# A change to a kernel

A Trainium2 kernel in Tile. Each change is traced through the code before it is run; then its result is given, and at the end why.

## The inputs

From the reference program:

~~~python
D_MODEL = 1024
BATCH = 1
SEQ = 256
DEPTH = 2
BRANCH_WIDTH = 512
N_BRANCHES = 3
SWA_Q_HEADS = 8
SWA_KV_HEADS = 2
SWA_GROUP = SWA_Q_HEADS // SWA_KV_HEADS
SWA_HEAD_DIM = BRANCH_WIDTH // SWA_Q_HEADS
WINDOW = 128
N_BUCKETS = 32
MAX_DISTANCE = 128
CONV_CHANNELS = BRANCH_WIDTH
CONV_WIDTH = 31
MLA_HEADS = 8
MLA_Q_RANK = 256
MLA_KV_RANK = 128
MLA_NOPE_DIM = 64
MLA_ROPE_DIM = 32
MLA_V_DIM = BRANCH_WIDTH // MLA_HEADS
ROPE_THETA = 10000.0
Q_BLOCK = 128
D_FF = 4 * D_MODEL
EPS = 1e-6
NEG_INF = -1e30
IN_SPLIT_SIZES = (
    SWA_Q_HEADS * SWA_HEAD_DIM,
    SWA_KV_HEADS * SWA_HEAD_DIM,
    SWA_KV_HEADS * SWA_HEAD_DIM,
    2 * CONV_CHANNELS,
    MLA_Q_RANK,
    MLA_KV_RANK,
    MLA_ROPE_DIM,
    N_BRANCHES * D_MODEL,
)
IN_COLS = sum(IN_SPLIT_SIZES)
IN_SPLIT_POINTS = tuple(sum(IN_SPLIT_SIZES[: i + 1]) for i in range(len(IN_SPLIT_SIZES) - 1))
GRID_W = 64
CTX_LEN = 256
RET_HEADS = 4
RET_DK = 128
RET_DV = 128
RET_CHUNK = 128
NA_HEADS = 8
def setup_inputs(seed=0):
    out = dict(first_inputs(seed))
    for name, value in second_inputs(seed + 1).items():
        if name != "x":
            out[name + "_2"] = value
    return out
def setup_inputs(seed=0):
    import zlib
    import numpy as np
    out = dict(_drawn_inputs(seed))
    spreads = {}
    factors = {'swa_sinks': 7.705,
     'g_q_norm': 8.0,
     'g_kv_norm': 4.817,
     'b_dw': 2.871,
     'b_conv_ln': 5.753,
     'ctx_2': 3.421,
     'b_mod_2': 5.042,
     'ab_log_decay_2': 28.64,
     'ab_rpb_2': 64.0,
     'pool_scale_2': 5.812,
     'moe_b_r1_2': 40.706,
     'moe_b_r2_2': 46.406}
    for name, (base, spread) in spreads.items():
        noise = np.random.default_rng([zlib.crc32(name.encode()), seed]).standard_normal(out[name].shape)
        drawn = base * np.exp(spread * noise) if base else spread * noise
        out[name] = jnp.asarray(drawn.astype(out[name].dtype))
    for name, factor in factors.items():
        out[name] = (out[name] * factor).astype(out[name].dtype)
    return out
~~~

## The kernel

This version passes the check below. Parts that the changes do not touch are left out, as marked.

~~~python
import math
from contextlib import ExitStack
import numpy as np
import concourse.bass as bass
import concourse.tile as tile
from concourse import mybir
F32 = mybir.dt.float32
F32R = mybir.dt.float32r
BF16 = mybir.dt.bfloat16
I32 = mybir.dt.int32
AF = mybir.ActivationFunctionType
ALU = mybir.AluOpType
AX = mybir.AxisListType
# ... lines 14 to 16 left out
D = 1024
# ... lines 18 to 36 left out
    k2 = np.arange(256)[None, :]
# ... lines 38 to 49 left out
    k2 = np.arange(256)[None, :]
# ... lines 51 to 54 left out
    off, parts, o = {}, [], 0
# ... lines 56 to 58 left out
        off[n] = (o, a.shape[1])
# ... lines 60 to 63 left out
    off, o = {}, 0
    for n, w in items:
        off[n] = (o, w)
# ... lines 67 to 80 left out
ALPHA = 4 ** 0.25
# ... lines 82 to 147 left out
    w1 = np.asarray(i["moe_w_r1_2"])
    w2 = np.asarray(i["moe_w_r2_2"]).transpose(0, 2, 1, 3).reshape(2, D, 32)
# ... lines 150 to 152 left out
    pw = np.asarray(i["pool_w_2"])[0]
# ... lines 154 to 173 left out
PA_W = [("gmix", 16), ("gmlp", 16), ("gfin", 8), ("sink", 16), ("gq", 4), ("gkv", 2), ("taps", 248),
# ... lines 175 to 214 left out
class K:
# ... lines 216 to 218 left out
    def dump(self, name, ap):
        if name in self.dbg:
            self.nc.sync.dma_start(self.dbg[name], ap)
    def pool(self, st, name, bufs=1, **kw):
        return st.enter_context(self.tc.tile_pool(name=name, bufs=bufs, reuse_waits="tile", **kw))
    def const(self, pool, items, name, key, eng=None):
        off, a = pack(items)
# ... lines 226 to 230 left out
        hi = self.whp.tile([128, 2048], F32R, name="wh")
        nc.scalar.copy(hi, raw)
        lo = self.wlp.tile([128, 2048], F32R, name="wl")
        nc.vector.tensor_sub(lo, raw, hi.bitcast(F32))
        return hi, lo
    def load_w(self, src, split=True):
# ... lines 237 to 239 left out
    def mm3(self, ps, wh, wl, xh, xl, start, stop):
        nc = self.nc
        nc.tensor.matmul(ps, wh, xh, start=start, stop=False, skip_group_check=True)
        nc.tensor.matmul(ps, wh, xl, start=False, stop=False, skip_group_check=True)
        nc.tensor.matmul(ps, wl, xh, start=False, stop=stop, skip_group_check=True)
    def mmt(self):
        return self.pmm.tile([128, 2, 256], F32, name="mm")
    def smt(self):
        return self.psm.tile([128, 512], F32, name="sm")
    def proj(self, srcs, x, blocks=4, width=512, kh=4, banks=None, k0=0, last=True):
        banks = banks or [self.mmt() for _ in range(blocks // 2)]
        for s, src in enumerate(srcs):
# ... lines 252 to 264 left out
        for s, src in enumerate(srcs):
# ... lines 266 to 277 left out
    def b2(r, n=2):
        return r[:, None, :].to_broadcast([128, n, 256])
    def split_to(self, src, scale=None, hi=None, lo=None):
        nc = self.nc
        if scale is None:
            nc.scalar.copy(hi, src)
            nc.vector.tensor_sub(lo, src, hi.bitcast(F32))
        else:
            nc.scalar.mul(hi, src, scale)
            nc.vector.scalar_tensor_tensor(lo, src, scale, hi.bitcast(F32), op0=ALU.mult, op1=ALU.subtract)
# ... lines 288 to 292 left out
        for _ in range(iters):
# ... lines 294 to 297 left out
    def s256(self, name, bufs=1):
        return self.sp.tile([128, 256], F32, name=name, bufs=bufs)
# ... lines 300 to 302 left out
        self.pmod = self.pool(self.ctx, "pmod", 1, space=PSUM)
        self.psm = self.pool(self.ctx, "psm", 3, space=PSUM)
        self.pmd = self.pool(self.ctx, "pmd", 1, space=PSUM)
        self.xT = self.cp.tile([128, 8, 256], F32, name="xT")
# ... lines 307 to 309 left out
        self.ident, self.ones = ck("ident"), ck("ones")
    def open_ab(self):
        st = self.sab = ExitStack()
# ... lines 313 to 315 left out
        self.hp = self.pool(st, "hp", 1)
        self.sp = self.pool(st, "sp", 1)
# ... lines 318 to 320 left out
        st = self.sa = ExitStack()
# ... lines 322 to 326 left out
    def a4(self, name, tag, bufs, shape=(128, 4, 256), dt=F32):
# ... lines 328 to 361 left out
        st = ExitStack()
# ... lines 363 to 404 left out
            oh = tp.tile([128, 4, 512], BF16, name="oh", bufs=2)
# ... lines 406 to 424 left out
        hi = self.hp.tile([128, 8, 256], F32R, name="xgh")
        lo = self.hp.tile([128, 8, 256], F32R, name="xgl")
# ... lines 427 to 434 left out
        ps = self.smt()
# ... lines 436 to 446 left out
    def layer_a(self, l):
# ... lines 448 to 456 left out
        C, P = self.C, self.P
# ... lines 458 to 462 left out
        nc.scalar.activation(ug, ug, AF.Tanh, scale=0.5)
# ... lines 464 to 470 left out
        ps = self.smt()
# ... lines 472 to 483 left out
        ps = self.proj([t["wcq"][l]], xg, blocks=2, width=256, kh=8)[0]
# ... lines 485 to 487 left out
        for b, ps in enumerate(banks):
# ... lines 489 to 532 left out
        for _ in mods:
            pass
        zh = self.hp.tile([128, 8, 256], F32R, name="xgh")
        zl = self.hp.tile([128, 8, 256], F32R, name="xgl")
# ... lines 537 to 549 left out
        live = set(range(len(gens)))
# ... lines 551 to 562 left out
        mx, nm, den, rd, es = sm8("mx"), sm8("nm"), sm8("den"), sm8("rd"), sm8("es")
# ... lines 564 to 601 left out
        yh, yl = self.ytile("yah"), self.ytile("yal")
# ... lines 603 to 606 left out
            yps = self.pmd.tile([128, 512], F32, name="md")
# ... lines 608 to 627 left out
        sq = self.ring("sqc", (128, 3, 256))
        nc.scalar.activation(sq, cc, AF.Square)
        ps = self.smt()
# ... lines 631 to 638 left out
        for hp in range(4):
# ... lines 640 to 658 left out
        for hp in range(4):
# ... lines 660 to 669 left out
        yh, yl = self.ytile("ych"), self.ytile("ycl")
# ... lines 671 to 673 left out
            yps = self.pmd.tile([128, 4, 128], F32, name="md")
# ... lines 675 to 690 left out
        acc = self.a4("cacc", "cacc", 1)
# ... lines 692 to 704 left out
        ps = self.smt()
        for c in range(4):
            nc.tensor.matmul(ps[:, 0:256], self.ones, acc[:, c, :], start=(c == 0), stop=(c == 3))
        mu = self.s256("mr")
        nc.vector.tensor_scalar(mu, ps[:, 0:256], 1.0 / 512, None, op0=ALU.mult)
        nc.vector.tensor_sub(acc, acc, self.b2(mu, 4))
        sq = self.ring("csq")
        nc.scalar.activation(sq, acc, AF.Square)
        ps = self.smt()
# ... lines 714 to 723 left out
        nc.scalar.activation(sq, acc, AF.Tanh, scale=0.5)
        nc.vector.scalar_tensor_tensor(acc, sq, 1.0, acc, op0=ALU.add, op1=ALU.mult)
        yh, yl = self.ytile("ybh"), self.ytile("ybl")
        self.split_to(acc, 0.5, hi=yh, lo=yl)
# ... lines 728 to 731 left out
        acc = [self.smt() for _ in range(3)] + [self.pmd.tile([128, 512], F32, name="md")]
# ... lines 733 to 754 left out
        ps = self.mmt()
# ... lines 756 to 777 left out
        nc.scalar.activation(sg, cv, AF.Tanh, scale=0.5)
        nc.vector.scalar_tensor_tensor(sg, sg, 1.0, cv, op0=ALU.add, op1=ALU.mult)
        sc = self.cp.tile([128, 8, 32], F32, name="sc32")
# ... lines 781 to 788 left out
            ps = self.pmod.tile([128, 512], F32, name="mod")
# ... lines 790 to 797 left out
            pt = self.pmod.tile([128, 512], F32, name="mod")
# ... lines 799 to 812 left out
        st = self.sbx = ExitStack()
# ... lines 814 to 866 left out
    def ctx_part(self):
# ... lines 868 to 873 left out
        src = lambda c: [t["wab"][c, h] for h in range(2)]
        kc, vc, kd = (self.n4(n, (128, 2, 512)) for n in ("kc", "vc", "kd"))
        for b, ps in enumerate(self.rows_proj(src(0), x)):
            nc.vector.tensor_copy(kc[:, b, :], ps)
        for b, ps in enumerate(self.rows_proj(src(1), x)):
            nc.vector.tensor_copy(vc[:, b, :], ps)
        wd = self.sp.tile([128, 2, 2, 4], F32, name="cdec")
# ... lines 881 to 887 left out
        for d in range(2):
# ... lines 889 to 891 left out
            for h in range(4):
                for b in range(2):
                    nc.tensor.matmul(ps[:, h * 128:(h + 1) * 128], kd[:, b, h * 128:(h + 1) * 128],
                                     vc[:, b, h * 128:(h + 1) * 128], start=(b == 0), stop=(b == 1),
                                     skip_group_check=True)
            nc.scalar.copy(self.St[:, d].rearrange("p h e -> p (h e)"), ps)
        self.nkc = self.pb.tile([128, 4, 256], F32, name="nkc")
        for b, ps in enumerate(self.proj(src(2), x)):
            nc.vector.tensor_copy(self.nkc[:, 2 * b:2 * b + 2, :], ps)
        self.nvc = self.pb.tile([128, 2, 512], F32, name="nvc")
        for b, ps in enumerate(self.rows_proj(src(3), x)):
            nc.vector.tensor_copy(self.nvc[:, b, :], ps)
    def rope_x(self, banks, dst, tab):
        nc = self.nc
        c, s = self.CB(tab + "c"), self.CB(tab + "s")
        for b, ps in enumerate(banks):
            o = dst[:, 2 * b:2 * b + 2, :]
            tmp = self.mp()
# ... lines 910 to 913 left out
    def mixer(self):
        nc, t = self.nc, self.t
        m = self.mc[0]
        hi = self.hp.tile([128, 8, 256], F32R, name="xgh")
        lo = self.hp.tile([128, 8, 256], F32R, name="xgl")
        x = lambda part, k: (hi, lo)[part][:, k, :]
        self.modulated(lambda k: self.xT[:, k, :], m[:, 0:8], m[:, 8:16], lambda k: x(0, k), lambda k: x(1, k))
        nc.vector.tensor_scalar(self.xT, self.xT, ALPHA, None, op0=ALU.mult)
        src = lambda c: [t["wab"][c, h] for h in range(2)]
        nqT = self.n4("nqT")
        for b, ps in enumerate(self.proj(src(6), x)):
            nc.vector.tensor_copy(nqT[:, 2 * b:2 * b + 2, :], ps)
        nkT = self.n4("nkT")
        for b, ps in enumerate(self.proj(src(2), x)):
            nc.vector.tensor_copy(nkT[:, 2 * b:2 * b + 2, :], ps)
        nv = self.n4("nv", (128, 2, 512))
        for b, ps in enumerate(self.rows_proj(src(3), x)):
# ... lines 931 to 934 left out
        def g_ret():
            rq, rk = self.n4("rq"), self.n4("rk")
            rv, rg = self.n4("rv", (128, 2, 512)), self.n4("rg", (128, 2, 512))
            self.rope_x(self.proj(src(4), x), rq, "q")
            yield
            self.rope_x(self.proj(src(0), x), rk, "k")
            yield
            for b, ps in enumerate(self.rows_proj(src(1), x)):
                nc.vector.tensor_copy(rv[:, b, :], ps)
            yield
            for b, ps in enumerate(self.rows_proj(src(5), x)):
                tg = self.mp((128, 512))
                nc.scalar.activation(tg, ps, AF.Tanh, scale=0.5)
                nc.vector.scalar_tensor_tensor(rg[:, b, :], tg, 1.0, ps, op0=ALU.add, op1=ALU.mult)
            yield
            out["ret"] = yield from self.retention(rq, rk, rv, rg)
        self.weave([(g_na(), 18), (g_ret(), 12), (iter(()), 1)])
        for c in range(2):
            banks = None
            for s, key in ((1, "na"), (0, "ret")):
                y = out[key]
                banks = self.proj([t["wabo"][c, s]], lambda part, k: y[part][:, k, :], banks=banks, k0=4 * (1 - s),
                                  last=(s == 0))
            for b in range(4):
# ... lines 959 to 987 stand in the diff
        yh, yl = yt("nah"), yt("nal")
        s8 = lambda n: self.sp.tile([128, 8], F32, name=n, bufs=2)
        for blk in range(2):
            yps = self.pmd.tile([128, 4, 128], F32, name="md")
            den, mx, nm, rd = s8("den"), s8("mx"), s8("nm"), s8("rd")
            for h in range(8):
                pr = slice((h % 2) * 64, (h % 2) * 64 + 64)
                hc = slice(h, h + 1)
                q = nqT[pr, h // 2, blk * 128:(blk + 1) * 128]
                ps = self.smt()
                nc.tensor.matmul(ps[:, 0:256], q, nkT[pr, h // 2, :], start=True, stop=True)
                nc.tensor.matmul(ps[:, 256:512], q, self.nkc[pr, h // 2, :], start=True, stop=True)
                P = self.ptp.tile([128, 512], F32, name="nP", tag="PT")
# ... lines 1001 to 1003 left out
                nc.vector.tensor_reduce(mx[:, hc], P, axis=AX.X, op=ALU.max)
                nc.vector.tensor_scalar(nm[:, hc], mx[:, hc], -1.0, None, op0=ALU.mult)
                nc.scalar.activation(P, P, AF.Exp, bias=nm[:, hc], accum_out=den[:, hc])
                nc.vector.reciprocal(rd[:, hc], den[:, hc])
                nc.vector.tensor_scalar(P, P, rd[:, hc], None, op0=ALU.mult)
                pt = self.smt()
                for kt in range(4):
                    nc.tensor.transpose(pt[:, kt * 128:(kt + 1) * 128], P[:, kt * 128:(kt + 1) * 128], self.ident)
                sb = self.pb.tile([128, 4, 128], F32, name="nPT", bufs=2)
                nc.scalar.copy(sb.rearrange("p a b -> p (a b)"), pt)
                for kt in range(4):
                    v = nv[:, kt, h * 64:(h + 1) * 64] if kt < 2 else self.nvc[:, kt - 2, h * 64:(h + 1) * 64]
                    nc.tensor.matmul(yps[pr, h // 2, :], v, sb[:, kt, :], start=(kt == 0), stop=(kt == 3),
                                     skip_group_check=True)
                yield
            sl = slice(blk * 128, (blk + 1) * 128)
            self.split_to(yps, hi=yh[:, :, sl], lo=yl[:, :, sl])
        return yh, yl
    def retention(self, rq, rk, rv, rg):
        nc, CB = self.nc, self.CB
        o, sq = self.n4("oret", (128, 2, 512)), self.n4("gsq", (128, 2, 512))
        ops = [self.mmt().rearrange("p a b -> p (a b)") for _ in range(2)]
        for h in range(4):
# ... lines 1027 to 1031 left out
            for d in range(2):
                nc.scalar.activation(qd[:, d, :], CB("qpos")[:, d * 256:(d + 1) * 256], AF.Exp,
                                     scale=self.lg[:, d * 4 + h:d * 4 + h + 1])
            nc.vector.tensor_mul(qd, qd, self.b2(rq[:, h, :]))
            for b in range(2):
                tk = slice(b * 128, (b + 1) * 128)
                out = ops[b][:, h * 128:(h + 1) * 128]
                for j in range(2):
                    nc.tensor.matmul(out, att[:, j, tk], rv[:, j, h * 128:(h + 1) * 128], start=(j == 0), stop=False,
                                     skip_group_check=True)
                for d in range(2):
                    nc.tensor.matmul(out, qd[:, d, tk], self.St[:, d, h, :], start=False, stop=(d == 1),
                                     skip_group_check=True)
            yield
        mu, va, r = (self.sp.tile([128, 8], F32, name=n) for n in ("gmu", "gva", "gr"))
        for b in range(2):
            nc.scalar.copy(o[:, b, :], ops[b])
        o8 = o.rearrange("p b (h e) -> p (b h) e", h=4)
        nc.vector.tensor_reduce(mu, o8, axis=AX.X, op=ALU.add)
        nc.vector.tensor_scalar(mu, mu, 1.0 / 128, None, op0=ALU.mult)
        nc.vector.tensor_sub(o8, o8, mu[:, :, None].to_broadcast([128, 8, 128]))
        nc.scalar.activation(sq, o, AF.Square)
        nc.vector.tensor_reduce(va, sq.rearrange("p b (h e) -> p (b h) e", h=4), axis=AX.X, op=ALU.add)
# ... lines 1055 to 1057 left out
        nc.vector.tensor_mul(o8, o8, r[:, :, None].to_broadcast([128, 8, 128]))
        nc.vector.scalar_tensor_tensor(o, o, 0.5, rg, op0=ALU.mult, op1=ALU.mult)
        yh, yl = self.n4("rth", dt=F32R), self.n4("rtl", dt=F32R)
        for b in range(2):
            ps = self.smt().rearrange("p (a b) -> p a b", a=4)
            for h in range(4):
                nc.tensor.transpose(ps[:, h, :], o[:, b, h * 128:(h + 1) * 128], self.ident)
            sl = slice(b * 128, (b + 1) * 128)
            self.split_to(ps, hi=yh[:, :, sl], lo=yl[:, :, sl])
        return yh, yl
    def pool_prep(self):
        nc, t = self.nc, self.t
        self.plh = self.trp.tile([128, 4, 512], F32R, name="plwh", tag="trl")
        self.pll = []
        for g in range(4):
            raw = self.hdp.tile([128, 512], F32, name="plw", tag="hT")
            nc.gpsimd.dma_start(raw, t["poolw"][:, g * 512:(g + 1) * 512])
# ... lines 1075 to 1100 stand in the diff
            for s in range(g):
                w = 2 ** s
                n = self.hdp.tile([128, 2, 272], F32, name="pls", tag="th")
                nc.vector.tensor_add(n[:, :, lo + w:hi - w], b[:, :, lo:hi - 2 * w], b[:, :, lo + 2 * w:hi])
# ... lines 1105 to 1132 stand in the diff
        for b in range(2):
# ... lines 1134 to 1237 stand in the diff
                    k = k2 * 2 + kk
# ... lines 1239 to 1265 stand in the diff
                        nc.tensor.matmul(ps[e * 64:(e + 1) * 64, :], x[:, k, c0:c0 + 64],
                                         wts[l, p][j][e][k // 4][:, (k % 4) * 512:(k % 4 + 1) * 512], start=(k == 0),
                                         stop=(k == 7), skip_group_check=True)
                outs.append(ps)
            g, u = outs
            th = self.hdp.tile([128, 512], F32, name="th")
            hd = self.hdp.tile([128, 512], F32, name="hd")
            nc.scalar.activation(th, g, AF.Tanh, scale=0.5)
            V.scalar_tensor_tensor(th, th, 1.0, g, op0=ALU.add, op1=ALU.mult)
            V.scalar_tensor_tensor(hd.rearrange("p (k a) -> p a k", k=4), th.rearrange("p (a k) -> p a k", k=4), 0.5,
# ... lines 1276 to 1288 stand in the diff
                        nc.tensor.matmul(ps[e * 64:(e + 1) * 64, :], hT[:, k, e * 64:(e + 1) * 64],
                                         wts[l, p][2][e][k // 2][:, o:o + 512], start=(k == 0), stop=(k == 3),
# ... lines 1291 to 1297 stand in the diff
                    o = acc[dd // 2][:, dd % 2, :]
                    nc.tensor.matmul(o, yh[:, cs], sct[p], start=(p == 0 and dd % 2 == 0), stop=False, skip_group_check=True)
# ... lines 1300 to 1312 stand in the diff
                                   op0=ALU.mult, op1=ALU.add)
    def loads(self, l, p):
        t = self.t
        def load(src, k):
            w = []
            v = src.rearrange("(p k) c -> p k c", k=k)
            for h in range(2):
                wt = self.mwp.tile([128, 2048], F32, name="mw")
                self.nc.sync.dma_start(wt.rearrange("p (k c) -> p k c", k=k // 2), v[:, h * k // 2:(h + 1) * k // 2, :])
                w.append(wt)
            return w
        self.wts[l, p] = [[load(t[n][l, 2 * p + e], k) for e in range(2)] for n, k in (("wg", 8), ("wu", 8), ("wdn2", 4))]
    def open_mw(self):
        st = self.smw = ExitStack()
        self.mwp = self.pool(st, "mwp", 12, side="right")
        self.wts = {}
    def open_c(self):
        st = self.sc = ExitStack()
        pc = self.pool(st, "pc")
        self.CC = self.const(pc, consts_c(), "cc", "cC", self.nc.gpsimd)
        self.wr = pc.tile([128, 2, 8, 36], F32, name="wr")
# ... lines 1334 to 1388 stand in the diff
        po, pw = offsets(PA_W)
        pa = self.cp.tile([128, pw], F32, name="ppa")
        nc.scalar.dma_start(pa, t["pA"])
        bo, bw = offsets(PB_W)
        pb = self.cp.tile([128, bw], F32, name="ppb")
        nc.gpsimd.dma_start(pb, t["pB"])
        self.P = lambda n: pa[:, po[n][0]:po[n][0] + po[n][1]]
        self.PB = lambda n: pb[:, bo[n][0]:bo[n][0] + bo[n][1]]
        self.mc = [self.cp.tile([128, 48], F32, name="mc0"), self.cp.tile([128, 48], F32, name="mc1")]
        self.mctx = self.cp.tile([128, 16], F32, name="mctx")
    def run(self, out):
        nc = self.nc
        self.params()
        self.setup()
        self.open_ab()
        for l in range(2):
            self.layer_a(l)
# ... lines 1406 to 1411 stand in the diff
                                           op0=ALU.mult, op1=ALU.mult)
        self.dump("xf", self.xT)
        self.ctx_part()
        self.mixer()
# ... lines 1416 to 1436 stand in the diff
def build(tc, t, out):
    with ExitStack() as ctx:
        k = K(tc, ctx, t)
        k.run(out)
# ... lines 1441 to 1454 left out
~~~

## The check

Each version is built for the chip and then run in the instruction-level simulator with its race detector on. The run must end, and the outputs must be finite and agree with the reference within bounds. A version can fail by a data race, a semaphore race, a deadlock, NaN or inf, wrong values, a read of memory that it has not written, or a refusal by the build. The simulator fills memory that was never written with NaN and refuses most reads of bytes that still belong to an earlier tile. Tile gives a tile its slot at its first write; tiles of one tag take their slots in the order in which the code first writes them, while other ready work may be reordered; a deadlock over slots is found when the kernel is built.

## Change 1, to the kernel above

~~~diff
--- before.py
+++ after.py
@@ -959,29 +959,60 @@
                 kk = c * 4 + b
                 nc.vector.scalar_tensor_tensor(self.xT[:, kk, :], banks[b // 2][:, b % 2, :], m[:, 16 + kk:17 + kk],
                                                self.xT[:, kk, :], op0=ALU.mult, op1=ALU.add)
-    def post_norm(self, i, j):
+    def affines(self):
+        nc = self.nc
+        g, b = self.PB("lng"), self.PB("lnb")
+        self.aff = {}
+        for i, j, m, o in ((0, 0, 0, 24), (0, 1, 1, 0), (1, 0, 1, 24)):
+            c = (i * 2 + j) * 8
+            gs, bs = g[:, c:c + 8], b[:, c:c + 8]
+            sh, sc = self.mc[m][:, o:o + 8], self.mc[m][:, o + 8:o + 16]
+            t = self.cp.tile([128, 4, 8], F32, name=f"aff{i}{j}")
+            nc.vector.tensor_scalar(t[:, 0, :], gs, ALPHA, None, op0=ALU.mult)
+            nc.vector.tensor_scalar(t[:, 1, :], bs, ALPHA, None, op0=ALU.mult)
+            nc.vector.tensor_mul(t[:, 2, :], gs, sc)
+            nc.vector.tensor_mul(t[:, 3, :], bs, sc)
+            nc.vector.tensor_add(t[:, 3, :], t[:, 3, :], sh)
+            self.aff[i, j] = t
+    def post_norm(self, i, j, mod=None, out=None):
         nc, ha = self.nc, self.xT
         ps = self.smt()
         for k in range(8):
             nc.tensor.matmul(ps[:, 0:256], self.ones, ha[:, k, :], start=(k == 0), stop=(k == 7))
-        mu = self.s256("mr")
-        nc.vector.tensor_scalar(mu, ps[:, 0:256], 1.0 / D, None, op0=ALU.mult)
-        ps = self.smt()
+        ps2 = self.smt()
         for h in range(4):
             sl = slice(2 * h, 2 * h + 2)
-            nc.vector.tensor_sub(ha[:, sl, :], ha[:, sl, :], self.b2(mu))
+            nc.vector.scalar_tensor_tensor(ha[:, sl, :], self.b2(ps[:, 0:256]), -1.0 / D, ha[:, sl, :], op0=ALU.mult,
+                                           op1=ALU.add)
             sq = self.mp()
             nc.scalar.activation(sq, ha[:, sl, :], AF.Square)
             for k in range(2):
-                nc.tensor.matmul(ps[:, 0:256], self.ones, sq[:, k, :], start=(h + k == 0), stop=(h == 3 and k == 1))
+                nc.tensor.matmul(ps2[:, 0:256], self.ones, sq[:, k, :], start=(h + k == 0), stop=(h == 3 and k == 1))
         r, v = self.s256("mr"), self.s256("v")
-        nc.vector.tensor_scalar(v, ps[:, 0:256], 1.0 / D, 1e-5, op0=ALU.mult, op1=ALU.add)
+        nc.vector.tensor_scalar(v, ps2[:, 0:256], 1.0 / D, 1e-5, op0=ALU.mult, op1=ALU.add)
         self.rsqrt(r, v, 256)
-        g, b = self.PB("lng"), self.PB("lnb")
+        if mod is None:
+            g, b = self.PB("lng"), self.PB("lnb")
+            for k in range(8):
+                c = (i * 2 + j) * 8 + k
+                nc.vector.scalar_tensor_tensor(ha[:, k, :], ha[:, k, :], g[:, c:c + 1], r, op0=ALU.mult, op1=ALU.mult)
+                nc.scalar.activation(ha[:, k, :], ha[:, k, :], AF.Identity, bias=b[:, c:c + 1])
+                if k % 2:
+                    eng = nc.sync if k % 4 == 1 else nc.gpsimd
+                    eng.dma_start(out[:, k - 1:k + 1, :], ha[:, k - 1:k + 1, :])
+            return
+        a = self.aff[i, j]
+        for h in range(4):
+            sl = slice(2 * h, 2 * h + 2)
+            nc.vector.tensor_mul(ha[:, sl, :], ha[:, sl, :], self.b2(r))
+            for k in (2 * h, 2 * h + 1):
+                if k % 2:
+                    nc.scalar.activation(mod(k), ha[:, k, :], AF.Identity, bias=a[:, 3, k:k + 1], scale=a[:, 2, k:k + 1])
+                else:
+                    nc.vector.tensor_scalar(mod(k), ha[:, k, :], a[:, 2, k:k + 1], a[:, 3, k:k + 1], op0=ALU.mult,
+                                            op1=ALU.add)
         for k in range(8):
-            c = (i * 2 + j) * 8 + k
-            nc.vector.scalar_tensor_tensor(ha[:, k, :], ha[:, k, :], g[:, c:c + 1], r, op0=ALU.mult, op1=ALU.mult)
-            nc.scalar.activation(ha[:, k, :], ha[:, k, :], AF.Identity, bias=b[:, c:c + 1])
+            nc.scalar.activation(ha[:, k, :], ha[:, k, :], AF.Identity, bias=a[:, 1, k:k + 1], scale=a[:, 0, k:k + 1])
     def na(self, nqT, nkT, nv):
         nc = self.nc
         yt = lambda n: self.pb.tile([128, 4, 256], F32R, name=n, tag="nay", bufs=2)
@@ -1075,26 +1106,23 @@
             lo = self.yp.tile([128, 512], F32R, name="plwl", tag="yh" if g < 2 else "yl")
             self.split_to(raw, hi=self.plh[:, g, :], lo=lo)
             self.pll.append(lo)
-        self.prc = self.scp.tile([128, 4, 256], F32, name="prc", tag="prc", bufs=1)
-        nc.gpsimd.dma_start(self.prc.rearrange("p g t -> p (g t)"), t["cP"])
+        self.prc = self.xs()[:, 0:4, :]
+        nc.gpsimd.dma_start(self.prc, t["cP"].rearrange("p (g t) -> p g t", g=4))
         self.pls2 = self.sp.tile([128, 8], F32, name="pls2")
         nc.vector.tensor_mul(self.pls2, self.PB("psc"), self.mc[1][:, 16:24])
+        self.plp = []
+        for g in range(4):
+            hp = self.hdp.tile([128, 2, 272], F32, name="plp", bufs=4)
+            nc.gpsimd.memset(hp[:, :, 0:8], 0.0)
+            nc.gpsimd.memset(hp[:, :, 264:272], 0.0)
+            self.plp.append(hp)
     def pool_mixer(self):
         nc, ha = self.nc, self.xT
-        m = self.mc[1]
-        hp = self.dmp.tile([128, 8, 272], F32, name="plp", tag="Dm")
-        nc.gpsimd.memset(hp[:, :, 0:8], 0.0)
-        nc.gpsimd.memset(hp[:, :, 264:272], 0.0)
         zh = self.trp.tile([128, 8, 256], F32R, name="plzh", tag="trh")
         zl = self.xsp.tile([128, 8, 256], F32R, name="plzl", tag="xs")
-        wt = lambda g, k, b: (self.plh[:, g, k * 256 + b * 128:k * 256 + b * 128 + 128],
-                              self.pll[g][:, k * 256 + b * 128:k * 256 + b * 128 + 128])
         for g in range(4):
             gs = slice(2 * g, 2 * g + 2)
-            for k in (2 * g, 2 * g + 1):
-                nc.vector.tensor_scalar(hp[:, k, 8:264], ha[:, k, :], m[:, 8 + k:9 + k], m[:, k:k + 1], op0=ALU.mult,
-                                        op1=ALU.add)
-            a = hp[:, gs, :]
+            a = self.plp[g]
             b = self.hdp.tile([128, 2, 272], F32, name="pls", tag="th")
             nc.vector.tensor_add(b[:, :, 1:272], a[:, :, 0:271], a[:, :, 1:272])
             lo, hi = 1, 272
@@ -1105,28 +1133,25 @@
                 lo, hi, b = lo + w, hi - w, n
             z = self.hdp.tile([128, 2, 256], F32, name="plz", tag="hd")
             nc.vector.tensor_mul(z, b[:, :, 8:264], self.prc[:, g, None, :].to_broadcast([128, 2, 256]))
-            nc.vector.tensor_sub(z, z, hp[:, gs, 8:264])
+            nc.vector.tensor_sub(z, z, a[:, :, 8:264])
             self.split_to(z, hi=zh[:, gs, :], lo=zl[:, gs, :])
             ps = self.mmt()
             for b in range(2):
                 for k in range(2):
-                    wh, wl = wt(g, k, b)
-                    self.mm3(ps[:, b, :], wh, wl, zh[:, 2 * g + k, :], zl[:, 2 * g + k, :], start=(k == 0 and b == 0),
-                             stop=(k == 1))
-            nc.vector.tensor_scalar(ha[:, gs, :], ha[:, gs, :], ALPHA, None, op0=ALU.mult)
+                    cs = slice(k * 256 + b * 128, k * 256 + b * 128 + 128)
+                    self.mm3(ps[:, b, :], self.plh[:, g, cs], self.pll[g][:, cs], zh[:, 2 * g + k, :], zl[:, 2 * g + k, :],
+                             start=(k == 0 and b == 0), stop=(k == 1))
             for b in range(2):
                 kk = 2 * g + b
                 nc.vector.scalar_tensor_tensor(ha[:, kk, :], ps[:, b, :], self.pls2[:, kk:kk + 1], ha[:, kk, :],
                                                op0=ALU.mult, op1=ALU.add)
-    def moe(self, l):
+    def xs(self):
+        return self.xsp.tile([128, 8, 256], F32, name="xs")
+    def moe(self, l, tT):
         nc, t, CC, tc = self.nc, self.t, self.CC, self.tc
+        V = nc.vector
         m = self.mc[l]
-        xs = lambda: self.xsp.tile([128, 8, 256], F32, name="xs")
-        tT = xs()
-        for k in range(8):
-            nc.vector.tensor_scalar(tT[:, k, :], self.xT[:, k, :], m[:, 32 + k:33 + k], m[:, 24 + k:25 + k], op0=ALU.mult,
-                                    op1=ALU.add)
-        nc.vector.tensor_scalar(self.xT, self.xT, ALPHA, None, op0=ALU.mult)
+        flat = lambda ps: ps.rearrange("p a b -> p (a b)")
         lgt = self.sp.tile([128, 2, 36], F32, name="lgt")
         ps = self.mmt()
         wr = self.wr[:, l]
@@ -1134,104 +1159,90 @@
             for k in range(8):
                 nc.tensor.matmul(ps[:, b, 0:36], tT[:, k, b * 128:(b + 1) * 128], wr[:, k, :], start=(k == 0), stop=(k == 7))
         br = self.PB("br")[:, l * 36:(l + 1) * 36]
-        nc.vector.tensor_add(lgt, ps[:, :, 0:36], br[:, None, :].to_broadcast([128, 2, 36]))
+        V.tensor_add(lgt, ps[:, :, 0:36], br[:, None, :].to_broadcast([128, 2, 36]))
+        sm = lambda name, n: self.sp.tile([128, 2, n], F32, name=name)
+        bc = lambda a, n: a.to_broadcast([128, 2, n])
+        iota = CC("iota")[:, None, :]
+        def first_max(x, n, name):
+            mx, oh, ix, mi = sm(name + "m", 1), sm(name + "o", n), sm("ix", 32)[:, :, 0:n], sm("mi", 1)
+            V.tensor_reduce(mx, x, axis=AX.X, op=ALU.max)
+            V.tensor_tensor(oh, x, bc(mx, n), op=ALU.is_ge)
+            V.scalar_tensor_tensor(ix, oh, -64.0, bc(iota[:, :, 0:n], n), op0=ALU.mult, op1=ALU.add)
+            V.tensor_reduce(mi, ix, axis=AX.X, op=ALU.min)
+            V.tensor_tensor(oh, ix, bc(mi, n), op=ALU.is_equal)
+            return mx, oh
+        gm, og = first_max(lgt[:, :, 0:4], 4, "g")
+        off = sm("off", 4)
+        V.tensor_scalar(off, og, -1.0, 1.0e38, op0=ALU.add, op1=ALU.mult)
+        le = sm("le", 32)
+        for b in range(2):
+            V.tensor_tensor(le[:, b].rearrange("p (g e) -> p g e", g=4), lgt[:, b, 4:36].rearrange("p (g e) -> p g e", g=4),
+                            off[:, b, :, None].to_broadcast([128, 4, 8]), op=ALU.add)
+        v1, o1 = first_max(le, 32, "a")
+        V.scalar_tensor_tensor(le, o1, -3.0e38, le, op0=ALU.mult, op1=ALU.add)
+        v2, o2 = first_max(le, 32, "b")
+        A = sm("selA", 32)
+        V.tensor_add(A, o1, o2)
+        ps = flat(self.mmt())
+        nc.tensor.matmul(ps[:, 0:32], CC("tri"), A[:, 0], start=True, stop=True)
+        nc.tensor.matmul(ps[:, 32:64], CC("tri"), A[:, 1], start=True, stop=False)
+        nc.tensor.matmul(ps[:, 32:64], self.ones, A[:, 0], start=False, stop=True)
+        nc.tensor.matmul(ps[:, 64:96], self.ones, A[:, 0], start=True, stop=False)
+        nc.tensor.matmul(ps[:, 64:96], self.ones, A[:, 1], start=False, stop=True)
+        pos = sm("pos", 32)
+        V.tensor_scalar(pos, A, -1.0, 1000.0, op0=ALU.add, op1=ALU.mult)
+        V.tensor_add(pos, pos, ps[:, 0:64].rearrange("p (b e) -> p b e", b=2))
+        dms = [None] * 8
+        def dispatch(q):
+            d = self.dmp.tile([128, 2, 4, 64], F32R, name="Dm")
+            for b in range(2):
+                V.tensor_tensor(d[:, b], CC("iota")[:, None, 0:64].to_broadcast([128, 4, 64]),
+                                pos[:, b, 4 * q:4 * q + 4, None].to_broadcast([128, 4, 64]), op=ALU.is_equal)
+            dms[q] = d
+        dispatch(0)
         trh = self.trp.tile([128, 2, 1024], F32R, name="trh")
         trl = self.trp.tile([128, 2, 1024], F32R, name="trl")
         for b in range(2):
             for c in range(2):
-                ps = self.mmt().rearrange("p a b -> p (a b)")
+                pr = flat(self.mmt())
                 for k in range(4):
-                    nc.tensor.transpose(ps[:, k * 128:(k + 1) * 128], tT[:, c * 4 + k, b * 128:(b + 1) * 128], self.ident)
-                iv = ps.rearrange("p (a k) -> p k a", k=8)
+                    nc.tensor.transpose(pr[:, k * 128:(k + 1) * 128], tT[:, c * 4 + k, b * 128:(b + 1) * 128], self.ident)
+                iv = pr.rearrange("p (a k) -> p k a", k=8)
                 oh = trh[:, b].rearrange("p (k a) -> p k a", k=8)[:, :, c * 64:(c + 1) * 64]
                 ol = trl[:, b].rearrange("p (k a) -> p k a", k=8)[:, :, c * 64:(c + 1) * 64]
                 nc.scalar.copy(oh, iv)
-                nc.vector.tensor_sub(ol, iv, oh.bitcast(F32))
-        V = nc.vector
-        sm = lambda name, n: self.sp.tile([128, 2, n], F32, name=name)
-        bc = lambda a, n: a.to_broadcast([128, 2, n])
-        i8 = CC("iota")[:, None, 0:8]
-        lgg, lge = lgt[:, :, 0:4], lgt[:, :, 4:36]
-        def first_max(x, n, name):
-            mx, oh, ix, mi = sm(name + "m", 1), sm(name + "o", n), sm(name + "i", n), sm(name + "j", 1)
-            V.tensor_reduce(mx, x, axis=AX.X, op=ALU.max)
-            V.tensor_tensor(oh, x, bc(mx, n), op=ALU.is_ge)
-            V.scalar_tensor_tensor(ix, oh, -64.0, bc(i8[:, :, 0:n], n), op0=ALU.mult, op1=ALU.add)
-            V.tensor_reduce(mi, ix, axis=AX.X, op=ALU.min)
-            V.tensor_tensor(oh, ix, bc(mi, n), op=ALU.is_equal)
-            return mx, oh
-        gm, og = first_max(lgg, 4, "g")
-        ge = sm("ge", 4)
-        V.tensor_sub(ge, lgg, bc(gm, 4))
+                V.tensor_sub(ol, iv, oh.bitcast(F32))
+        ge, gs, w1, w2 = sm("ge", 4), sm("gs", 1), sm("w1", 1), sm("w2", 1)
+        V.tensor_sub(ge, lgt[:, :, 0:4], bc(gm, 4))
         nc.scalar.activation(ge, ge, AF.Exp)
-        gs = sm("gs", 1)
         V.tensor_reduce(gs, ge, axis=AX.X, op=ALU.add)
         V.reciprocal(gs, gs)
-        le, tmp = sm("le", 8), sm("let", 8)
-        V.tensor_mul(le, lge[:, :, 0:8], bc(og[:, :, 0:1], 8))
-        for g in range(1, 4):
-            V.tensor_mul(tmp, lge[:, :, g * 8:g * 8 + 8], bc(og[:, :, g:g + 1], 8))
-            V.tensor_add(le, le, tmp)
-        v1, o1 = first_max(le, 8, "a")
-        le2 = sm("le2", 8)
-        V.scalar_tensor_tensor(le2, o1, -3.0e38, le, op0=ALU.mult, op1=ALU.add)
-        v2, o2 = first_max(le2, 8, "b")
-        w2, w1 = sm("w2", 1), sm("w1", 1)
         V.tensor_sub(w2, v2, v1)
         nc.scalar.activation(w2, w2, AF.Exp)
         V.tensor_scalar(w1, w2, 1.0, None, op0=ALU.add)
         V.reciprocal(w1, w1)
         V.tensor_mul(w1, w1, gs)
         V.tensor_mul(w2, w2, w1)
-        sel8, wt8 = sm("sel8", 8), sm("wt8", 8)
-        V.tensor_add(sel8, o1, o2)
-        V.tensor_mul(wt8, o1, bc(w1, 8))
-        V.tensor_mul(tmp, o2, bc(w2, 8))
-        V.tensor_add(wt8, wt8, tmp)
-        A, comb = self.sp.tile([128, 2, 32], F32, name="selA"), self.sp.tile([128, 2, 32], F32, name="comb")
-        for b in range(2):
-            ob = og[:, b, :, None].to_broadcast([128, 4, 8])
-            V.tensor_mul(A[:, b].rearrange("p (g e) -> p g e", g=4), sel8[:, b, None, :].to_broadcast([128, 4, 8]), ob)
-            V.tensor_mul(comb[:, b].rearrange("p (g e) -> p g e", g=4), wt8[:, b, None, :].to_broadcast([128, 4, 8]), ob)
-        ps = self.mmt().rearrange("p a b -> p (a b)")
-        nc.tensor.matmul(ps[:, 0:32], CC("tri"), A[:, 0], start=True, stop=True)
-        nc.tensor.matmul(ps[:, 32:64], CC("tri"), A[:, 1], start=True, stop=False)
-        nc.tensor.matmul(ps[:, 32:64], self.ones, A[:, 0], start=False, stop=True)
-        nc.tensor.matmul(ps[:, 64:96], self.ones, A[:, 0], start=True, stop=False)
-        nc.tensor.matmul(ps[:, 64:96], self.ones, A[:, 1], start=False, stop=True)
-        pos = self.sp.tile([128, 2, 32], F32, name="pos")
-        V.tensor_scalar(pos, A, -1.0, 1000.0, op0=ALU.add, op1=ALU.mult)
-        V.tensor_add(pos, pos, ps[:, 0:64].rearrange("p (b e) -> p b e", b=2))
+        comb = sm("comb", 32)
+        V.tensor_mul(comb, o1, bc(w1, 32))
+        V.tensor_mul(o2, o2, bc(w2, 32))
+        V.tensor_add(comb, comb, o2)
+        ov = sm("ov", 32)
+        V.scalar_tensor_tensor(ov, pos, 63.5, comb, op0=ALU.is_ge, op1=ALU.mult)
         cnt = self.sp.tile([128, 1], F32, name="cnt")
         V.tensor_reduce(cnt, ps[:, 64:96], axis=AX.X, op=ALU.max)
         cnti = self.sp.tile([128, 1], I32, name="cnti")
         V.tensor_copy(cnti, cnt)
-        Dm = self.dmp.tile([128, 2, 32, 64], F32R, name="Dm")
-        for b in range(2):
-            V.tensor_tensor(Dm[:, b], CC("iota")[:, None, 0:64].to_broadcast([128, 32, 64]),
-                            pos[:, b, :, None].to_broadcast([128, 32, 64]), op=ALU.is_equal)
-        self.dump(f"comb{l}", comb)
-        ov = self.sp.tile([128, 2, 32], F32, name="ov")
-        V.scalar_tensor_tensor(ov, pos, 63.5, comb, op0=ALU.is_ge, op1=ALU.mult)
-        rv = nc.values_load(cnti[0:1, 0:1], min_val=0, max_val=256)
-        with tc.If(rv > 64):
-            self.overflow(l, ov, tT)
         acc = [self.smt() for _ in range(3)] + [self.pmd.tile([128, 512], F32, name="md")]
         acc = [a.rearrange("p (a b) -> p a b", a=2) for a in acc]
-        Df = Dm.bitcast(F32)
-        wsl = self.sp.tile([128, 16], F32, name="wsl")
-        pw = self.mmt().rearrange("p a b -> p (a b)")
-        for p in range(16):
-            for b in range(2):
-                nc.tensor.matmul(pw[:, 2 * p:2 * p + 2], Df[:, b, 2 * p:2 * p + 2, :].rearrange("p e s -> p (e s)"),
-                                 comb[:, b, 2 * p:2 * p + 2], start=(b == 0), stop=(b == 1))
-        pv = pw[:, 0:32].rearrange("p (a c) -> p a c", c=2)
-        V.tensor_copy(wsl[0:64, :], pv[0:64, :, 0])
-        V.tensor_copy(wsl[64:128, :], pv[64:128, :, 1])
         xsel = [None] * 8
         sct = [None] * 16
+        wsl = [None] * 16
         def gather(q):
-            x = xs()
+            if q:
+                dispatch(q)
+            x = self.xs()
+            d = dms[q].rearrange("p b e s -> p b (e s)")
             for k2 in range(4):
                 ps = self.pmod.tile([128, 2, 256], F32, name="mod")
                 for kk in range(2):
@@ -1239,27 +1250,37 @@
                     n = 0
                     for tr in (trh, trl):
                         for b in range(2):
-                            nc.tensor.matmul(ps[:, kk, :], tr[:, b, k * 128:(k + 1) * 128],
-                                             Dm[:, b, 4 * q:4 * q + 4, :].rearrange("p e s -> p (e s)"),
+                            nc.tensor.matmul(ps[:, kk, :], tr[:, b, k * 128:(k + 1) * 128], d[:, b],
                                              start=(kk == 0 and n == 0), stop=(n == 3), skip_group_check=True)
                             n += 1
-                nc.scalar.copy(x[:, 2 * k2:2 * k2 + 2, :], ps)
+                if k2 % 2:
+                    V.tensor_copy(x[:, 2 * k2:2 * k2 + 2, :], ps)
+                else:
+                    nc.scalar.copy(x[:, 2 * k2:2 * k2 + 2, :], ps)
             xsel[q] = x
+        def scatter(q):
+            d = dms[q].bitcast(F32).rearrange("p b e s -> p b (e s)")
             for pp in range(2):
                 p = 2 * q + pp
+                cs = slice(pp * 128, pp * 128 + 128)
                 ps = self.pmod.tile([128, 2, 256], F32, name="mod")
                 for b in range(2):
-                    nc.tensor.transpose(ps[:, 0, b * 128:(b + 1) * 128],
-                                        Df[:, b, 2 * p:2 * p + 2, :].rearrange("p e s -> p (e s)"), self.ident)
+                    nc.tensor.transpose(ps[:, 0, b * 128:(b + 1) * 128], d[:, b, cs], self.ident)
+                for b in range(2):
+                    nc.tensor.matmul(ps[:, 1, 0:2], d[:, b, cs], comb[:, b, 2 * p:2 * p + 2], start=(b == 0), stop=(b == 1),
+                                     skip_group_check=True)
                 s = self.scp.tile([128, 256], F32R, name="sct")
-                nc.vector.tensor_copy(s, ps[:, 0, :])
-                sct[p] = s
+                w = self.scp.tile([128, 1], F32, name="wsl")
+                V.tensor_copy(s, ps[:, 0, :])
+                V.tensor_copy(w[0:64], ps[0:64, 1, 0:1])
+                V.tensor_copy(w[64:128], ps[64:128, 1, 1:2])
+                sct[p], wsl[p] = s, w
         wts = self.wts
         def gateup(p):
             x = xsel[p // 2]
             outs = []
             for j in range(2):
-                ps = self.mmt().rearrange("p a b -> p (a b)")
+                ps = flat(self.mmt())
                 for k in range(8):
                     for e in range(2):
                         c0 = (p % 2) * 128 + e * 64
@@ -1276,13 +1297,13 @@
                                    u.rearrange("p (a k) -> p a k", k=4), op0=ALU.mult, op1=ALU.mult)
             return hd
         def down(p, hd):
-            ps = self.mmt().rearrange("p a b -> p (a b)")
+            ps = flat(self.mmt())
             for k in range(4):
                 nc.tensor.transpose(ps[:, k * 128:(k + 1) * 128], hd[:, k * 128:(k + 1) * 128], self.ident)
             hT = self.hdp.tile([128, 4, 128], F32, name="hT")
             nc.scalar.copy(hT.rearrange("p a b -> p (a b)"), ps)
             for half in range(2):
-                ps = self.mmt().rearrange("p a b -> p (a b)")
+                ps = flat(self.mmt())
                 for k in range(4):
                     for e in range(2):
                         o = (k % 2) * 1024 + half * 512
@@ -1291,7 +1312,7 @@
                                          skip_group_check=True)
                 yh = self.yp.tile([128, 512], F32R, name="yh")
                 yl = self.yp.tile([128, 512], F32R, name="yl")
-                self.split_to(ps, wsl[:, p:p + 1], hi=yh, lo=yl)
+                self.split_to(ps, wsl[p], hi=yh, lo=yl)
                 for d in range(4):
                     dd = half * 4 + d
                     cs = slice(d * 128, (d + 1) * 128)
@@ -1300,13 +1321,20 @@
                     nc.tensor.matmul(o, yl[:, cs], sct[p], start=False, stop=(p == 15), skip_group_check=True)
         gather(0)
         prev = gateup(0)
+        scatter(0)
         for p in range(1, 16):
             if p % 2 == 0:
                 gather(p // 2)
             self.loads(l, p)
             cur = gateup(p)
             down(p - 1, prev)
+            if p % 2 == 0:
+                scatter(p // 2)
             prev = cur
+            if p == 5:
+                rv = nc.values_load(cnti[0:1, 0:1], min_val=0, max_val=256)
+                with tc.If(rv > 64):
+                    self.overflow(l, ov, trh, trl)
         down(15, prev)
         for k in range(8):
             V.scalar_tensor_tensor(self.xT[:, k, :], acc[k // 2][:, k % 2, :], m[:, 40 + k:41 + k], self.xT[:, k, :],
@@ -1334,55 +1362,65 @@
         self.nc.gpsimd.dma_start(self.wr.rearrange("p l k c -> p (l k c)"), self.t["wr"])
         self.xsp = self.pool(st, "xsp", 2)
         self.trp = self.pool(st, "trp", 1)
-        self.dmp = self.pool(st, "dmp", 1)
-        self.scp = self.pool(st, "scp", 3)
+        self.dmp = self.pool(st, "dmp", 2)
+        self.scp = self.pool(st, "scp", 4)
         self.hdp = self.pool(st, "hdp", 2)
         self.yp = self.pool(st, "yp", 2)
         self.sp = self.pool(st, "sp3", 1)
         self.ptp = self.pool(st, "ptp3", 2)
-    def overflow(self, l, ov, tT):
+    def overflow(self, l, ov, trh, trl):
         nc, t, tc = self.nc, self.t, self.tc
         V = nc.vector
         m = self.mc[l]
-        ps = self.mmt().rearrange("p a b -> p (a b)")
+        flat = lambda ps: ps.rearrange("p a b -> p (a b)")
+        ps = flat(self.mmt())
         for b in range(2):
             nc.tensor.transpose(ps[0:32, b * 128:(b + 1) * 128], ov[:, b, :], self.ident)
         ovT = self.yp.tile([32, 256], F32, name="ovT", tag="yh")
         V.tensor_copy(ovT, ps[0:32, 0:256])
         nc.sync.dma_start(t["scr_ov"], ovT)
+        tT = self.xs()
+        for k in range(8):
+            ps = self.mmt()
+            for b in range(2):
+                o = ps[:, 0, b * 128:(b + 1) * 128]
+                cs = slice(k * 128, (k + 1) * 128)
+                nc.tensor.matmul(o, trh[:, b, cs].bitcast(F32), self.ident, start=True, stop=False)
+                nc.tensor.matmul(o, trl[:, b, cs].bitcast(F32), self.ident, start=False, stop=True)
+            V.tensor_copy(tT[:, k, :], ps[:, 0, :])
         with tc.For_i(0, 32, 1) as i:
             row = self.yp.tile([128, 256], F32, name="ovr", tag="yh")
             nc.sync.dma_start(row, t["scr_ov"][bass.ds(i, 1), :].broadcast_to([128, 256]))
-            acc = [self.smt() for _ in range(3)] + [self.pmd.tile([128, 512], F32, name="md")]
-            acc = [a.rearrange("p (a b) -> p a b", a=2) for a in acc]
+            hid = [self.hdp.tile([128, 2, 256], F32, name="ohd", tag="th") for _ in range(2)]
             for c in range(4):
-                cs = slice(c * 128, (c + 1) * 128)
                 pg = self.mmt()
                 for j, src in enumerate((t["wg"], t["wu"])):
-                    w = self.hdp.tile([128, 4, 128], F32, name="ow", tag="th")
+                    v = src[l, bass.ds(i, 1), :, c * 128:(c + 1) * 128].rearrange("o (p k) c -> p (o k) c", k=8)
                     for kh in range(2):
-                        if kh:
-                            w = self.hdp.tile([128, 4, 128], F32, name="ow", tag="th")
-                        nc.sync.dma_start(w, src[l, bass.ds(i, 1), kh * 512:(kh + 1) * 512, cs].rearrange(
-                            "o (k p) c -> p (o k) c", p=128))
+                        w = self.hdp.tile([128, 4, 128], F32, name="ow", tag="hT")
+                        nc.sync.dma_start(w, v[:, kh * 4:kh * 4 + 4, :])
                         for k in range(4):
                             nc.tensor.matmul(pg[:, j, :], w[:, k, :], tT[:, kh * 4 + k, :], start=(j + kh + k == 0),
                                              stop=(kh == 1 and k == 3), skip_group_check=True)
-                th = self.hdp.tile([128, 256], F32, name="oth", tag="hd")
+                h = hid[c // 2][:, c % 2, :]
+                th = self.hdp.tile([128, 256], F32, name="oth", tag="hT")
                 nc.scalar.activation(th, pg[:, 0, :], AF.Tanh, scale=0.5)
                 V.scalar_tensor_tensor(th, th, 1.0, pg[:, 0, :], op0=ALU.add, op1=ALU.mult)
                 V.scalar_tensor_tensor(th, th, 0.5, pg[:, 1, :], op0=ALU.mult, op1=ALU.mult)
-                V.tensor_mul(th, th, row)
-                for d in range(2):
-                    wd = self.hdp.tile([128, 512], F32, name="owd", tag="hT")
-                    nc.sync.dma_start(wd, t["wdn2"][l, bass.ds(i, 1), cs, d * 512:(d + 1) * 512].rearrange("o p c -> (o p) c"))
-                    for k in range(4):
-                        dd = d * 4 + k
-                        nc.tensor.matmul(acc[dd // 2][:, dd % 2, :], wd[:, k * 128:(k + 1) * 128], th,
-                                         start=(c == 0 and dd % 2 == 0), stop=(c == 3), skip_group_check=True)
-            for k in range(8):
-                V.scalar_tensor_tensor(self.xT[:, k, :], acc[k // 2][:, k % 2, :], m[:, 40 + k:41 + k], self.xT[:, k, :],
-                                       op0=ALU.mult, op1=ALU.add)
+                V.tensor_mul(h, th, row)
+            for d in range(4):
+                ps = self.mmt()
+                for c in range(4):
+                    wd = self.hdp.tile([128, 256], F32, name="owd", tag="hT")
+                    nc.sync.dma_start(wd, t["wdn2"][l, bass.ds(i, 1), c * 128:(c + 1) * 128, d * 256:(d + 1) * 256].rearrange(
+                        "o p c -> (o p) c"))
+                    for k in range(2):
+                        nc.tensor.matmul(ps[:, k, :], wd[:, k * 128:(k + 1) * 128], hid[c // 2][:, c % 2, :],
+                                         start=(c == 0 and k == 0), stop=(c == 3), skip_group_check=True)
+                for k in range(2):
+                    dd = d * 2 + k
+                    V.scalar_tensor_tensor(self.xT[:, dd, :], ps[:, k, :], m[:, 40 + dd:41 + dd], self.xT[:, dd, :],
+                                           op0=ALU.mult, op1=ALU.add)
     def params(self):
         nc, t = self.nc, self.t
         self.cp = self.pool(self.ctx, "const")
@@ -1406,6 +1444,7 @@
         self.sa.close()
         self.open_b()
         self.decay_tables()
+        self.affines()
         r = self.rms_stat(self.s256("mr"), self.mp)
         for k in range(8):
             nc.vector.scalar_tensor_tensor(self.xT[:, k, :], self.xT[:, k, :], self.P("gfin")[:, k:k + 1], r,
@@ -1416,21 +1455,19 @@
         self.sbx.close()
         self.open_mw()
         self.loads(0, 0)
-        self.post_norm(0, 0)
-        self.dump("xmix", self.xT)
         self.sab.close()
         self.open_c()
-        self.moe(0)
+        tT = self.xs()
+        self.post_norm(0, 0, lambda k: tT[:, k, :])
+        self.moe(0, tT)
         self.loads(1, 0)
         self.pool_prep()
-        self.post_norm(0, 1)
-        self.dump("h0", self.xT)
+        self.post_norm(0, 1, lambda k: self.plp[k // 2][:, k % 2, 8:264])
         self.pool_mixer()
-        self.post_norm(1, 0)
-        self.dump("hp", self.xT)
-        self.moe(1)
-        self.post_norm(1, 1)
-        nc.sync.dma_start(out, self.xT)
+        tT2 = self.xs()
+        self.post_norm(1, 0, lambda k: tT2[:, k, :])
+        self.moe(1, tT2)
+        self.post_norm(1, 1, out=out)
         self.sc.close()
         self.smw.close()
 _SCRATCH = [("scr_bk", (49152,), BF16), ("scr_bias", (8, 49152), F32), ("scr_ov", (32, 256), F32)]
~~~

### Trace

1. The hunks, in order.
- `affines` adds three `[128, 4, 8]` tiles in `cp`. `post_norm` reads its mean from PSUM, uses two `smt` banks and takes `mod`/`out`.
- `pool_prep` puts `prc` in tag `xs` and adds four `plp` tiles in `hdp`. `pool_mixer` drops its affine and its `ALPHA` scaling.
- `moe` takes `tT`, routes over 32 experts, and builds `Dm` per quarter (`dmp`, 2 slots). `wsl` is per pair in `scp`.
- The overflow `If` moves to `p == 5`. `overflow` rebuilds `tT` from `trh`/`trl` and uses only `mmt` PSUM.
- `open_c` changes bufs. `run` calls `affines`, reorders calls and stores per pair of rows.

2. Are the affine columns right? The removed code used `m[:, 32 + k]` as scale and `m[:, 24 + k]` as shift in `moe`, and `m[:, 8 + k]`, `m[:, k]` of `mc[1]` in the pool. The table `(0, 0, 0, 24), (0, 1, 1, 0), (1, 0, 1, 24)` gives shift at `o` and scale at `o + 8`: the same columns. Rows 2 and 3 become g·sc and b·sc+sh; rows 0 and 1 carry `ALPHA`. All four rows are written before the tile is stored in `self.aff`.

3. Is `mc[1]` complete when `affines` runs? Its writers stand in left-out lines. The printed `for _ in mods: pass` drains a generator in `layer_a`, and the mixer weaves `iter(())` in the third place, so no later printed writer exists. The exact writing lines cannot be seen; this remains a small risk.

4. `post_norm` operands: `self.b2(ps[:, 0:256])` is one PSUM input, and `ha` is in SBUF. The Trainium skill's PSUM page allows VectorE one PSUM tensor input, so this is legal. `ps` must live through h=3 while `ps2` accumulates, and `psm` has 3 slots. The banks differ, so the VectorE reads of `ps` do not meet the PE writes to `ps2`. For h=0: ha[0:2] becomes ha − sum/1024, is squared, and two matmuls run, the first with start. For h=3, k=1 stops. `mod(k)` reads `ha` after the `r` multiply, and only then does the last loop overwrite `ha` with the `ALPHA` form. Tile orders that WAR.

5. Is `post_norm(0, 0)` after `open_c` safe? `sab` is closed first, and `xT` lies in `cp`. `self.sp` and `self.ptp` are rebound by `open_c`. The earlier program called `post_norm(0, 1)` under those same pools, so the names serve.

6. `plp`: memsets cover 0:8 and 264:272, and `mod` covers 8:264 of each row k%2 in tile k//2. All 272 columns have a writer before `nc.vector.tensor_add(b[:, :, 1:272], a[:, :, 0:271], ...)`. Four tiles stand against `bufs=4`.

7. Tag `xs`, 2 slots, in order: tT, x0..x7, prc, plzl, tT2, then layer 1.
- x1 takes tT's slot. Its last reads are the router matmuls and the transposes, both before `gather(0)`, because `overflow` no longer takes it.
- prc and plzl then hold the two slots. tT2 is first written after `pool_mixer` has used both. No cycle.
- `overflow`'s `xs` tile comes between x2 and x3. x1 is finished at `gateup(3)`, so a slot is free at p=5.

8. Routing by values. `off` is 0 for the chosen group and −1e38 elsewhere, so `le` keeps the chosen logits exactly. After `o1 * -3.0e38`, the first choice is about −3e38, finite in fp32, below the −1e38 of masked entries, and the second maximum is again in the group. `ix = iota − 64·oh` picks the first of equal maxima for n=32, and iota reaches 64 columns by its other use. `A` is taken before `o2` is multiplied in place. `ix` and `mi` have one slot each; every call finishes its reads before the next call's write.

9. Does `ps`, held from the position matmuls to `cnt`, block `pr`? The four `pr` tiles need only one further `pmm` slot at a time, each freed by its copy and subtract. The count of `pmm` is left out, but `retention` holds two `mmt` tiles while other woven work takes more, so at least three exist. With one held, at least two rotate.

10. `Dm` by quarter. dispatch(0) takes one slot; gather(1) at p=2 takes the second. dispatch(2) at p=4 needs quarter 0 released, and its last reader is `scatter(0)`, emitted before p=1. dispatch(3) at p=6 needs scatter(1), emitted at p=2. The last, dispatch(7) at p=14, needs scatter(5) from p=10.

11. `scatter` PSUM: two transposes fill ps[:, 0, 0:256], then matmuls go to ps[:, 1, 0:2]. The `start` at b=0 clears bits over the bank but not data, as the PSUM page says, so the transposes survive. b=1 adds where b=0 set the bits. Column 0 is expert 2p for partitions 0–63, column 1 expert 2p+1 for 64–127: the old layout. `sct`/`wsl` slots: scatter(1) runs after down(1), scatter(2) after down(3); four suffice. down(2) at p=3 finds `wsl[2]`, written at p=2.

12. The `If` at p=5: does it ask for something held open? acc holds all three `smt` and `pmd`; `overflow` uses only `mmt`. `prev` is hd(5), in tag `hd`, and `overflow` uses `th`, `hT` and `yh`. Two `hid` tiles fill `th`; the `th` of gateup(5) is already read. `ow`, `oth` and `owd` rotate through the two `hT` slots with none held across a third. loads(5) waits on down(4), emitted before the `If`.

13. Overflow values. `trh` stores channel c·512 + a·8 + k at column k·128 + c·64 + a, so block k has row p = channel 8p + k. `matmul(trh, ident)` plus the `trl` term gives `tT[p, k]` = channel 8p+k. The weights use `"o (p k) c -> p (o k) c"`, k=8: the same order. Per b there is a complete start/stop group, and the second start leaves the first data. Hidden index c·128+p matches `wdn2` rows c·128.., and output dd = 2d+k matches column d·256 + k·128. The updates to `xT` are additions onto the already scaled residual, and the final loop adds later.

14. Space: `Dm` falls from 16384 B to two of 2048 B and `prc`'s 4096 B tile goes, against 8704 B for `plp`, 1024 B for one `sct` slot and small tiles. The net is a shrink. `out[:, k - 1:k + 1, :]` at k=1,3,5,7 covers all eight rows.

15. Is `self.split_to(ps, wsl[p], ...)` legal with a whole tile as scalar? Its shape is `[128, 1]`, which both engines accept per partition; tiles are used as access patterns throughout. No printed line refuses it.

16. Weighing: no fault was followed to a failure. The riskiest new access is the mid-accumulation `overflow` with its reads of `trh`/`trl`, closed by its PSUM use being `mmt` only and by the matching channel order. The unseen `mc[1]` writer and the bare-tile scalar leave some doubt. The forecast is that the version passes.

Verdict before the run: it passes the check (chance of passing: 82 in 100).

### Result

The version passed the check.

## Why change 1 passed

A near version deadlocked:

~~~text
DeadlockException: Deadlock detected!
Tile Dm_13096 (needed by I-13097, InstTensorTensor from kernel.py::1199) is waiting for a slot of tag 'Dm' (without tag= or offset=, a tile's tag is its name) of pool 'dmp' (bufs=2); all of that tag's slots are held by Dm_12520, Dm_12808.
Tile mod_12534 (needed by I-12535, InstMatmult from kernel.py::1253) is waiting for a slot of tag 'mod' (without tag= or offset=, a tile's tag is its name) of pool 'pmod' (bufs=1); all of that tag's slots are held by mod_12524.
[cut]
~~~

From that version to this one:

~~~diff
--- before.py
+++ after.py
@@ -1392,5 +1392,5 @@
             row = self.yp.tile([128, 256], F32, name="ovr", tag="yh")
             nc.sync.dma_start(row, t["scr_ov"][bass.ds(i, 1), :].broadcast_to([128, 256]))
-            hid = [self.hdp.tile([128, 2, 256], F32, name="ohd", tag="hd") for _ in range(2)]
+            hid = [self.hdp.tile([128, 2, 256], F32, name="ohd", tag="th") for _ in range(2)]
             for c in range(4):
                 pg = self.mmt()
@@ -1404,5 +1404,5 @@
                                              stop=(kh == 1 and k == 3), skip_group_check=True)
                 h = hid[c // 2][:, c % 2, :]
-                th = self.hdp.tile([128, 256], F32, name="oth", tag="th")
+                th = self.hdp.tile([128, 256], F32, name="oth", tag="hT")
                 nc.scalar.activation(th, pg[:, 0, :], AF.Tanh, scale=0.5)
                 V.scalar_tensor_tensor(th, th, 1.0, pg[:, 0, :], op0=ALU.add, op1=ALU.mult)
~~~

The easiest place to break is the moved `If`. At `p == 5`, `prev = cur` leaves hd(5) in tag `hd` (pool `hdp`, 2 slots), and its reader `down(5, prev)` comes only at p=6, after `self.overflow(l, ov, trh, trl)`. Slots held across the block are unavailable inside it: that rule follows from the code and Tile's slot behaviour.

The near version's two `ohd` tiles used `tag="hd"`. Both live until the `wdn2` matmuls, so both slots were needed while hd(5) kept one, and hd(5) could be freed only by work after the block.

Here `hid` uses `tag="th"`; gateup(5) has already read its `th`. Since `hid` fills that tag, `oth` moved to `tag="hT"`, where nothing is held for long.

The cut message prints no `hd` pair. It names Dm_13096 waiting on Dm_12520 and Dm_12808, and mod_12534 waiting on mod_12524 at a gather matmul. These are likely later gathers stalled behind the block: by emitted order `scatter` frees the older `Dm` tiles in time. The build found the cycle, so no program reached a chip.

The trace in hindsight. The forecast was right. Step 12 decided it: "prev is hd(5), in tag `hd`, and `overflow` uses `th`, `hT` and `yh`" is exactly the difference from the near version. Steps 1 and 10 misname a size: a `[128, 2, 4, 64]` `Dm` tile holds four of the 32 experts, so it is an eighth and not a quarter. Step 9's "at least three exist" is a guess: the printed `na` uses `smt` and `pmd`, and the `pmm` count and the other woven lines are left out. Steps 3 and 15 also rested on unseen lines or builder behaviour; the pass shows the build takes `wsl[p]` as a scalar and that `mc[1]` raised no fault. Step 13's channel order recounts correctly, but no run shown says whether the overflow branch was executed.

To carry over. When a block is moved into a software-pipelined loop, list every tile whose reader comes after the block, and check that enough slots of each tag remain for the block's tiles.
